# Two-layer transformer trunk with windowed attention, latent attention and gated projections

A Trainium2 kernel in Tile, and a series of changes to it. Each change is traced through the code, then its result is given.

The kernel runs two layers over 512 tokens: a low-rank projection, sliding-window heads, latent-attention heads, tanh gates, and an output projection built from seven block products. Weight work is kept in one list, `stream`, which `fill` and `drain_to` advance between the attention steps, so TensorE has weight matmuls to take there. Operands are split into a high and a low `float32r` part, and `mm3` sums three products of them in a PSUM bank. Most on-chip data lives in 83 `blk` tiles and eight `ps` banks; VectorE and ScalarE evacuate the banks, while GpSimd adds squares and starts the copies that sum weight blocks in DRAM. The framework orders every reader after its writer and gives slots per tag in the order of first writes.

## The inputs

The reference program's inputs, by name, type and shape:

~~~text
x: float32 [1, 512, 2048]
attn_norm_g: float32 [2, 2048]
w_in: float32 [2, 2048, 4032]
swa_sinks: float32 [2, 16]
q_a_norm_g: float32 [2, 384]
kv_a_norm_g: float32 [2, 256]
w_q_b: float32 [2, 384, 1536]
w_kv_b: float32 [2, 256, 2048]
w_out: float32 [2, 2048, 2048]
final_norm_g: float32 [2048]
~~~

## The kernel

This version passes the check below. Parts that the changes do not touch are left out, as marked.

~~~python
from contextlib import ExitStack
import numpy as np
import concourse.bass as bass
import concourse.tile as tile
from concourse import mybir
from concourse.masks import make_identity
from concourse._compat import with_exitstack
F32 = mybir.dt.float32
F32R = mybir.dt.float32r
I32 = mybir.dt.int32
AF = mybir.ActivationFunctionType
ALU = mybir.AluOpType
P = 128
D = 2048
S = 512
L = 2
NB = S // P
KT = D // P
EPS = 1e-6
NEG = -1e30
SWA_H = 16
SWA_D = 64
MLA_H = 8
QLR = 384
KVLR = 256
ROPE = 64
MLA_SCALE = 192 ** -0.5
SLOPES = [2.0 ** (-8.0 * (h + 1) / SWA_H) for h in range(SWA_H)]
NBLK = 83
WBUF = 4
RBUF = 3
AHEAD = 3
SAHEAD = (3, 6, 12)
LAG = 14
FETCH = (4, 6)
STORELAG = 26
TDMA = (3, 3, 4)
NWARM = (512, 512, 128)
RLEAD = 9
RSTEPS = (8, 3)
BLOCKS = {1: (0, 0), 2: (1, 0), 3: (1, 1)}
SUMS = {5: 0, 6: 1, 7: 2, 4: 3}
STAGE = {1: "A", 7: "E", 5: "B", 6: "B", 2: "D", 4: "D", 3: "C"}
FILLS = ([3, 6, 8, 8, 8, 8, 2, 2, 1, 4], [2, 4, 6, 9, 8, 7, 1, 4, 1, 4])
@with_exitstack
def trunk_kernel(ctx: ExitStack, tc, xT, x, g_in, w_lr, w_in, sinks, g_q, g_kv, w_qn, w_qr, w_kv, w_out, g_fin,
                 cos, sin, dist, tri, cmask, qscale, islope, out):
    nc = tc.nc
    const = ctx.enter_context(tc.tile_pool(name="const", bufs=1))
    blkp = ctx.enter_context(tc.tile_pool(name="blkp", bufs=NBLK))
    wp = ctx.enter_context(tc.tile_pool(name="wp", bufs=WBUF))
    small = ctx.enter_context(tc.tile_pool(name="small", bufs=6))
    rp = ctx.enter_context(tc.tile_pool(name="rp", bufs=1))
    dram = ctx.enter_context(tc.tile_pool(name="dram", bufs=1, space=bass.MemoryType.DRAM))
    psum = ctx.enter_context(tc.tile_pool(name="psum", bufs=8, space=bass.MemoryType.PSUM))
    def blk(dt=F32):
        return blkp.tile([P, S], dt, tag="blk", name="blk")
    def bank():
        return psum.tile([P, S], F32, tag="ps", name="ps")
    def sm4(n=NB):
        return small.tile([P, 8], F32, tag="sm", name="sm", bufs=32)[:, :n]
    def load_const(src, shape, name, eng=None):
        t = const.tile(shape, F32, name=name)
        if eng == "held":
            held.append((t, src))
        else:
            (eng or nc.gpsimd).dma_start(t, src)
        return t
    held = []
    g_in_sb = load_const(g_in, [P, L, KT], "g_in_sb", nc.scalar)
    ident = const.tile([P, P], F32, name="ident")
    make_identity(nc, ident)
    ones = const.tile([P, P], F32, name="ones")
    nc.vector.memset(ones, 1.0)
    ones_r = const.tile([P, P], F32R, name="ones_r")
    nc.vector.tensor_copy(ones_r, ones)
    warm = const.tile([P, 1], F32, name="warm")
    nc.scalar.activation(warm, ones[:, 0:1], AF.Tanh)
    wsrc = blk()
    nc.vector.memset(wsrc, 0.0)
    wps = bank()
    for n in NWARM:
        nc.tensor.matmul(wps[:, :n], lhsT=ones, rhs=wsrc[:, :n], start=True, stop=True)
    g_q_sb = load_const(g_q, [P, L, 3], "g_q_sb")
    g_kv_sb = load_const(g_kv, [P, L, 2], "g_kv_sb")
    dist_sb = load_const(dist, [P, 2 * P], "dist_sb", "held")
    cmask_sb = load_const(cmask, [P, S], "cmask_sb", "held")
    tri_sb = load_const(tri, [P, P], "tri_sb", "held")
    cos_sb = load_const(cos, [P, S], "cos_sb", "held")
    sin_sb = load_const(sin, [P, S], "sin_sb", "held")
    qsc_sb = load_const(qscale, [P, 8], "qsc_sb")
    isl_sb = load_const(islope, [P, SWA_H], "isl_sb")
    sink_sb = load_const(sinks.rearrange("(o l) h -> o (l h)", o=1).broadcast_to([P, L * SWA_H]), [P, L * SWA_H], "sink_sb")
    sdiv_sb = const.tile([P, L, SWA_H], F32, name="sdiv_sb")
    nc.vector.tensor_tensor(out=sdiv_sb, in0=sink_sb.rearrange("p (l h) -> p l h", l=L),
                            in1=isl_sb[:, None, :].broadcast_to([P, L, SWA_H]), op=ALU.mult)
    x_scr = dram.tile([S, D], F32, name="x_scr")
    t_scr = [dram.tile([4, 2, 4, P, 1024], F32, name=f"t_scr{l}") for l in range(L)]
    def split(src, hi, lo):
        nc.scalar.copy(hi, src)
        nc.vector.tensor_tensor(out=lo, in0=src, in1=hi.bitcast(F32), op=ALU.subtract)
    def split_scaled(src, g, hi, lo):
        nc.scalar.activation(hi, src, AF.Copy, scale=g)
        nc.vector.scalar_tensor_tensor(out=lo, in0=src, scalar=g, in1=hi.bitcast(F32), op0=ALU.mult, op1=ALU.subtract)
    def mm3(ps, lh, ll, rh, rl, first, last):
        nc.tensor.matmul(ps, lhsT=lh, rhs=rh, start=first, stop=False)
        nc.tensor.matmul(ps, lhsT=lh, rhs=rl, start=False, stop=False)
        nc.tensor.matmul(ps, lhsT=ll, rhs=rh, start=False, stop=last)
    def load_weight(src, n):
        raw = blk()
        nc.sync.dma_start(raw[:, :n], src)
        return raw, n
    def split_weight(rn):
        raw, n = rn
        hi, lo = blk(F32R), blk(F32R)
        split(raw[:, :n], hi[:, :n], lo[:, :n])
        return hi, lo
    def rsqrt(v, n):
        hx = sm4(n)
        nc.vector.tensor_scalar(out=hx, in0=v, scalar1=-0.5, scalar2=None, op0=ALU.mult)
        sh = small.tile([P, 8], I32, tag="shi", name="shi", bufs=2)[:, :n]
# ... lines 122 to 131 left out
        return y
    def token_sums(ps, col, accs, t0=0, n=NB):
        for tb in range(n):
            for i, a in enumerate(accs):
                nc.tensor.matmul(ps[:, col + tb:col + tb + 1], lhsT=a[:, (t0 + tb) * P:(t0 + tb + 1) * P], rhs=ones[:, 0:1],
                                 start=i == 0, stop=i == len(accs) - 1)
    def spread(r, n=NB):
        rh = small.tile([P, NB], F32R, tag="rh", name="rh", bufs=2)[:, :n]
        nc.vector.tensor_copy(rh, r)
        rl = sm4(n)
        nc.vector.tensor_tensor(out=rl, in0=r, in1=rh.bitcast(F32), op=ALU.subtract)
        ps = bank()
        for i, part in enumerate((rh.bitcast(F32), rl)):
            dg = blk(F32R)[:, :n * P]
            nc.vector.tensor_tensor(out=dg.rearrange("p (t c) -> p t c", c=P),
                                    in0=ident[:, None, :].broadcast_to([P, n, P]),
                                    in1=part[:, :, None].broadcast_to([P, n, P]), op=ALU.mult)
            nc.tensor.matmul(ps[:, :n * P], lhsT=ones_r, rhs=dg, start=i == 0, stop=i == 1)
        return ps
    def square_into(acc, src, first):
        if first:
            nc.scalar.activation(acc, src, AF.Square)
        else:
            sq = blk()[:, :src.shape[1]]
            nc.scalar.activation(sq, src, AF.Square)
            nc.gpsimd.tensor_tensor(out=acc, in0=acc, in1=sq, op=ALU.add)
    def mean_rsqrt(accs, t0=0, n=NB):
        ps = bank()
        token_sums(ps, 0, accs, t0, n)
        v = sm4(n)
        nc.vector.tensor_scalar(out=v, in0=ps[:, :n], scalar1=1.0 / D, scalar2=EPS, op0=ALU.mult, op1=ALU.add)
        return rsqrt(v, n)
# ... lines 164 to 172 left out
    class Piece:
        def __init__(self, src, c, tile_):
            self.src, self.c, self.t = src, c, tile_
            self.hl = None
        def load(self):
            o = (self.c % 2) * 512
            if o == 0:
                raw = wp.tile([P, 1024], F32, tag="wraw", name="wraw", bufs=RBUF)
# ... lines 181 to 184 left out
            hi = wp.tile([P, 512], F32R, tag="whi", name="whi")
            lo = wp.tile([P, 512], F32R, tag="wlo", name="wlo")
            split(raw[:, o:o + 512], hi, lo)
            self.hl = (hi, lo)
        def ready(self):
            return all(self.t.acts[self.c * 4 + j] is not None for j in range(4))
# ... lines 191 to 203 left out
        def __init__(self, acts, fin):
            self.acts, self.fin = acts, fin
        def pieces(self, src):
            return [Piece(src, c, self) for c in range(4)]
    class Low:
        n = 1
        ahead = AHEAD
        def __init__(self, l, kt, st, first, last):
            self.l, self.kt, self.st, self.first, self.last = l, kt, st, first, last
        def load(self):
            raw = wp.tile([P, 1024], F32, tag="wraw", name="wraw", bufs=RBUF)
            nc.sync.dma_start(raw[:, :704], w_lr[self.l, self.kt])
            hi, lo, hb, lb = (wp.tile([P, 512], F32R, tag=t, name=t) for t in ("whi", "wlo", "whi", "wlo"))
# ... lines 217 to 221 left out
        def ready(self):
            return self.st["acts"][self.kt] is not None
# ... lines 224 to 236 left out
    class Prod:
        n = 2
        @property
        def ahead(self):
            if self.st.l == L - 1 and self.q in (3, 4):
                return SAHEAD[2]
            return SAHEAD[15 in self.st.ys]
        def __init__(self, st, g, q, k, first, last, toks=(0, 1)):
            self.st, self.g, self.q, self.k, self.first, self.last, self.toks = st, g, q, k, first, last, toks
            self.n = len(toks)
            self.keep = False
        def src(self):
            st, g, kk = self.st, self.g, self.k // 2
            if self.q in BLOCKS:
                a, b = BLOCKS[self.q]
                return w_out[st.l, a, b, g, kk]
            return t_scr[st.l][SUMS[self.q], g, kk]
        def fetch(self):
            o = (self.k % 2) * 512
            self.raw = blk()
            nc.sync.dma_start(self.raw, self.src()[:, o:o + 512])
        def load(self):
# ... lines 259 to 262 left out
            else:
                hi = wp.tile([P, 512], F32R, tag="whi", name="whi")
                lo = wp.tile([P, 512], F32R, tag="wlo", name="wlo")
            split(raw, hi, lo)
            self.hl = (hi, lo)
        def ready(self):
            return (self.q, self.k) in self.st.S
# ... lines 270 to 287 left out
        def __init__(self, st, kt):
            self.st, self.kt = st, kt
        def load(self):
            pass
        def ready(self):
            while late and not all((t, self.kt // 4) in self.st.xt for t in range(NB)):
                late.pop(0)[1]()
            return True
# ... lines 296 to 307 left out
    def later(fn, lag=LAG):
        late.append((pos["n"] + lag, fn))
        late.sort(key=lambda e: e[0])
    def run_late(all_=False):
        while late and (all_ or late[0][0] <= pos["n"]):
            late.pop(0)[1]()
    def sums_after(l, t, n):
        if tlist[l]:
            g = small.tile([P, 1], F32, tag="gate", name="gate", bufs=2)
            tc.keep_in_program_order(nc.gpsimd.tensor_tensor(out=g, in0=t[:, 0:1], in1=t[:, 0:1], op=ALU.add))
        for _ in range(min(n, len(tlist[l]))):
            tc.keep_in_program_order(tlist[l].pop(0)())
    def plan_sums(l):
        def cp(dst, src):
            tlist[l].append(lambda: nc.gpsimd.dma_start(dst, src))
        def add(dst, src):
            tlist[l].append(lambda: nc.gpsimd.dma_start(dst, src, accum_op=ALU.add, max_dma_last_dim=1024))
        t, b = t_scr[l], w_out[l]
        for g in range(2):
            for k2 in range(2):
                two = [(g, k2 * 2 + i) for i in range(2)]
                for c in two:
                    cp(t[(2, *c)], b[(0, 1, *c)])
                    cp(t[(0, *c)], b[(0, 0, *c)])
                for c in two:
                    add(t[(2, *c)], b[(1, 1, *c)])
                    add(t[(0, *c)], b[(0, 1, *c)])
                for c in two:
                    cp(t[(1, *c)], t[(0, *c)])
                for c in two:
                    add(t[(1, *c)], b[(1, 1, *c)])
                for c in two:
                    cp(t[(3, *c)], t[(1, *c)])
                for c in two:
                    add(t[(3, *c)], b[(1, 0, *c)])
    def prefetch(upto):
        l = 0 if pos["i"] < marks.get((0, "out"), 1 << 30) else L - 1
        ahead = FETCH[pos["i"] >= marks.get((l, "gb", 7), 1 << 30)]
        while pos["fetched"] < min(upto + ahead, len(stream)):
            it = stream[pos["fetched"]]
            if isinstance(it, Prod):
                it.fetch()
            pos["fetched"] += 1
        while pos["loaded"] < min(upto, len(stream)):
            stream[pos["loaded"]].load()
            pos["loaded"] += 1
    def fill(n):
        while n > 0 and pos["i"] < len(stream):
            it = stream[pos["i"]]
            if pos["j"] == 0:
                prefetch(pos["i"] + 1 + it.ahead)
            if not it.ready():
                return
            it.step(pos["j"])
            n -= 1
            pos["n"] += 1
            run_late()
            pos["j"] += 1
            if pos["j"] == it.n:
                pos["j"] = 0
                pos["i"] += 1
    def drain_to(index):
        while pos["i"] < index:
            before = (pos["i"], pos["j"])
            fill(1)
            assert (pos["i"], pos["j"]) != before
    class Layer:
        pass
    def new_layer(l):
        st = Layer()
        st.l = l
        st.acts = [None] * KT
        st.low = {"acts": st.acts}
        st.ys, st.s12, st.S, st.want, st.done = {}, {}, {}, [], set()
        st.acc_ps, st.a, st.u, st.v, st.xt, st.ot, st.xv, st.m3 = ({} for _ in range(8))
        st.q, st.ga, st.gb, st.w = {}, {}, {}, {}
        return st
    layers = [new_layer(l) for l in range(L)]
    def kv_fin(st, which):
        def fin(ps):
            t = blk()
            nc.vector.tensor_tensor(out=t, in0=ps, in1=st.R, op=ALU.mult)
            st.kv[which] = t
        return fin
# ... lines 392 to 404 left out
    def gate_fin(st, d, i):
        def fin(ps):
            gz = blk()
            nc.vector.scalar_tensor_tensor(out=gz, in0=ps, scalar=0.5, in1=st.R, op0=ALU.mult, op1=ALU.mult)
            gt = blk()
            nc.scalar.activation(gt, gz, AF.Tanh)
            nc.vector.scalar_tensor_tensor(out=gt, in0=gt, scalar=1.0, in1=gz, op0=ALU.add, op1=ALU.mult)
            d[i] = gt
        return fin
    H = 256
# ... lines 415 to 463 left out
    def put_y(st, j, y):
        if j % 2 == 0:
            nc.vector.tensor_tensor(out=y[:, H:], in0=y[:, :H], in1=y[:, H:], op=ALU.subtract)
        st.ys[j] = y
        build(st)
# ... lines 469 to 480 left out
            def u_():
                nc.vector.tensor_tensor(out=u, in0=ps, in1=st.a[key], op=ALU.add)
            def v_():
                nc.vector.tensor_tensor(out=v, in0=u, in1=v, op=ALU.add)
            def c_():
                nc.vector.tensor_tensor(out=c, in0=st.acc_ps[5, g, s], in1=v, op=ALU.subtract)
                emit(st, 2 + s, 2 + g, c)
            def ux():
                nc.vector.tensor_tensor(out=u, in0=u, in1=st.xv.pop((s, 2 + g)), op=ALU.subtract)
            def vx():
                nc.vector.tensor_tensor(out=v, in0=v, in1=st.xv.pop((2 + s, g)), op=ALU.add)
# ... lines 492 to 511 left out
    def xsrc(st, t, f):
        return (x if st.l == 0 else x_scr)[t * P:(t + 1) * P, f * S:(f + 1) * S]
    def emit(st, t, f, c):
        l = st.l
        if not st.ot:
            st.ss = small.tile([P, 4 * NB], F32, tag="ss", name="ss", bufs=2)
# ... lines 518 to 521 left out
        def store():
            tc.keep_in_program_order(nc.sync.dma_start(x_scr[t * P:(t + 1) * P, f * S:(f + 1) * S], c))
# ... lines 524 to 553 left out
    def finish(st, t):
        s = st.ss[:, t * 4:(t + 1) * 4]
        if t < 2:
# ... lines 557 to 563 left out
            nc.vector.scalar_tensor_tensor(out=r, in0=b, scalar=1.5, in1=y, op0=ALU.add, op1=ALU.mult)
        else:
            v, w, z = sm4(2), sm4(1), sm4(1)
            nc.vector.tensor_tensor(out=v, in0=s[:, 0:2], in1=s[:, 2:4], op=ALU.add)
# ... lines 568 to 570 left out
        def put(f):
            c = st.ot[t, f]
            if f == 3 or t >= 2 and f == 1 or t == 0 and f == 2:
                nc.vector.scalar_tensor_tensor(out=c, in0=c, scalar=r, in1=st.gf[f], op0=ALU.mult, op1=ALU.mult)
            elif f > 0 or t != 1:
                nc.scalar.activation(c, c, AF.Copy, scale=r)
            else:
                nc.vector.tensor_scalar(out=c, in0=c, scalar1=r, scalar2=None, op0=ALU.mult)
            (nc.scalar if t == 1 and f == 2 else nc.sync).dma_start(out[t * P:(t + 1) * P, f * S:(f + 1) * S], c)
        for n, f in enumerate((3, 1, 0, 2)):
            if t < 2:
                put(f)
            else:
                later(lambda f=f: put(f), 2 + 3 * n)
    def out_items(st):
        def seq(g, q, ks, **kw):
            return [Prod(st, g, q, k, k == 0, k == 7, **kw) for k in ks]
        def both(q):
            return [i for k in range(8) for g in range(2) for i in seq(g, q, [k])]
        r = both(1)
        for q in (7, 5, 6, 2, 4):
            if q == 5:
                r += both(q)
                continue
            for g in range(2):
                r += seq(g, q, range(8))
        tail = seq(0, 3, range(8))
        if st.l < L - 1:
            tail += seq(1, 3, range(8))
            for n in range(4):
                for kt in (2 * n, 2 * n + 1):
                    tail.insert(len(tail) - 8 + 2 * n, Trans(layers[st.l + 1], kt))
        else:
            h0, h1 = (seq(1, 3, range(8), toks=(s,)) for s in range(2))
            for a, b in zip(h0, h1):
                a.keep = True
                b.load = (lambda a=a, b=b: setattr(b, "hl", a.hl))
                b.fetch = lambda: None
            tail += h0 + h1
        r += tail
        return r
    for l in range(L):
        st = layers[l]
        for kt in range(KT):
            if l > 0 and kt < 8 and kt % 2 == 1:
                stream += [Trans(st, kt + 7), Trans(st, kt + 8)]
            stream.append(Low(l, kt, st.low, kt == 0, kt == KT - 1))
        marks[l, "low"] = len(stream)
        plan_sums(l)
        st.kv = {}
        for which, t in (("k", 8), ("v", 9)):
            stream += Dense(st.acts, kv_fin(st, which)).pieces(w_in[l, t])
            marks[l, which] = len(stream)
        order = [("q", 0)]
        for i in range(8):
            if i < 7:
                order.append(("q", i + 1))
            order += [("ga", i), ("gb", i)]
        for kind, i in order:
            fin = q_fin(st, i) if kind == "q" else gate_fin(st, getattr(st, kind), i)
            t = {"q": i, "ga": 10 + i, "gb": 18 + i}[kind]
            stream += Dense(st.acts, fin).pieces(w_in[l, t])
            marks[l, kind, i] = len(stream)
        stream += out_items(st)
        marks[l, "out"] = len(stream)
    def low_rank(st):
        l = st.l
        ps = st.low["ps"]
        craw, accs = [], []
        for i in range(5):
# ... lines 641 to 643 left out
            if i in (0, 3):
                a = blk()
                accs.append(a)
                nc.scalar.activation(a, ps[i], AF.Square)
            else:
                square_into(accs[-1], ps[i], False)
        krp = ps[5]
        kra, krb = blk(), blk()
        nc.scalar.copy(kra[0:64], krp[64:128])
        nc.vector.tensor_tensor(out=kra[0:64], in0=krp[0:64], in1=kra[0:64], op=ALU.add)
        yield
        fps = bank()
        token_sums(fps, 0, accs[0:1])
        token_sums(fps, NB, accs[1:2])
        v8, w8, f8r = sm4(8), sm4(8), sm4(8)
        nc.vector.tensor_tensor(out=v8.rearrange("p (a t) -> p a t", a=2),
                                in0=fps[:, :8].rearrange("p (a t) -> p a t", a=2),
                                in1=st.r2[:, None, :].broadcast_to([P, 2, NB]), op=ALU.mult)
        nc.vector.tensor_scalar(out=w8[:, :4], in0=v8[:, :4], scalar1=1.0 / QLR, scalar2=EPS, op0=ALU.mult, op1=ALU.add)
        nc.vector.tensor_scalar(out=w8[:, 4:], in0=v8[:, 4:], scalar1=1.0 / KVLR, scalar2=EPS, op0=ALU.mult, op1=ALU.add)
        f8 = rsqrt(w8, 8)
        nc.vector.tensor_tensor(out=f8r.rearrange("p (a t) -> p a t", a=2), in0=f8.rearrange("p (a t) -> p a t", a=2),
                                in1=st.r[:, None, :].broadcast_to([P, 2, NB]), op=ALU.mult)
        yield
        chat = []
        fps = [spread(f8r[:, a * NB:(a + 1) * NB]) for a in range(2)]
        for a, (idx, gs) in enumerate(((range(3), g_q_sb), (range(3, 5), g_kv_sb))):
            fp = fps[a]
            for n, i in enumerate(idx):
                c = craw[i]
                nc.vector.scalar_tensor_tensor(out=c, in0=c, scalar=gs[:, l, n:n + 1], in1=fp, op0=ALU.mult, op1=ALU.mult)
                hi, lo = blk(F32R), blk(F32R)
                split(c, hi, lo)
                chat.append((hi, lo))
        st.qhat, st.kvhat = chat[:3], chat[3:]
        nc.vector.tensor_tensor(out=kra[0:64], in0=kra[0:64], in1=st.R[0:64], op=ALU.mult)
        nc.scalar.copy(krb[0:32], kra[32:64])
        nc.scalar.copy(krb[32:64], kra[0:32])
        nc.vector.tensor_tensor(out=krb[0:64], in0=krb[0:64], in1=sin_sb[0:64], op=ALU.mult)
        nc.vector.tensor_tensor(out=kra[0:64], in0=kra[0:64], in1=cos_sb[0:64], op=ALU.mult)
        nc.vector.tensor_tensor(out=kra[0:64], in0=kra[0:64], in1=krb[0:64], op=ALU.add)
        krh, krl = blk(F32R), blk(F32R)
# ... lines 686 to 725 left out
    def swa_scores(st, p, e):
# ... lines 727 to 731 left out
        for hb in range(2):
# ... lines 733 to 748 left out
            for qb, n, o, pt in todo:
# ... lines 750 to 753 left out
                nc.vector.tensor_tensor_reduce(out=pt, in0=o, in1=bias, scale=1.0,
                                               scalar=sdiv_sb[:, l, h:h + 1], op0=ALU.add, op1=ALU.max,
                                               accum_out=mx[:, qb:qb + 1])
                pv.append(pt)
        return pv, mx, pr
    def swa_softmax(st, p, e, pm):
# ... lines 760 to 762 left out
        nc.vector.tensor_scalar(out=nb, in0=mx, scalar1=-SLOPES[h], scalar2=None, op0=ALU.mult)
        for qb in range(NB):
            nc.scalar.activation(pv[qb], pv[qb], AF.Exp, bias=nb[:, qb:qb + 1], scale=SLOPES[h],
                                 accum_out=sm[:, qb:qb + 1])
# ... lines 767 to 772 left out
        nc.vector.tensor_tensor(out=c[:, 2 * P:].rearrange("p (q c) -> p q c", c=P), in0=both[:, :, 0, :],
                                in1=both[:, :, 1, :], op=ALU.add)
        nc.scalar.activation(c[:, :P], pv[0], AF.Copy, scale=rc[:, 0:1])
        c3 = c[:, P:].rearrange("p (q c) -> p q c", c=P)
        nc.vector.tensor_tensor(out=c3, in0=c3, in1=rc[:, 1:, None].broadcast_to([P, 3, P]), op=ALU.mult)
        return c
    def swa_transpose(cs, j, aside):
        tp = bank()
        for n in range(4):
            qb, e = 2 * j + n // 2, n % 2
            nc.tensor.transpose(tp[:, n * P:(n + 1) * P], cs[e][:, qb * P:(qb + 1) * P], identity=ident)
        ch, cl, oh, ol = (blk(F32R) for _ in range(4))
        split(tp, ch, cl)
        for whole, own in ((ch, oh), (cl, ol)):
            if aside:
                nc.gpsimd.affine_select(out=own.rearrange("p (n c) -> p n c", c=P),
                                        in_=whole.bitcast(F32).rearrange("p (n c) -> p n c", c=P),
                                        pattern=[[0, 4], [1, P]], channel_multiplier=-1, base=0,
                                        compare_op=ALU.is_ge, fill=0.0)
                continue
            nc.vector.tensor_tensor(out=own.rearrange("p (n c) -> p n c", c=P),
                                    in0=whole.bitcast(F32).rearrange("p (n c) -> p n c", c=P),
                                    in1=tri_sb[:, None, :].broadcast_to([P, 4, P]), op=ALU.mult)
        return (oh, ol), (ch, cl)
    def swa_av(st, p, j, pt, yt):
        g = p // 4
        own, whole = pt[j]
        av = bank()
        jobs = []
        for q2 in range(2):
            qb = 2 * j + q2
            w = slice(q2 * 256, (q2 + 1) * 256)
            jobs += [(st.VD, qb, t_, w) for t_ in own]
            if qb > 0:
                jobs += [(st.VS, qb - 1, t_, w) for t_ in whole]
        for n, (v, kb, t_, w) in enumerate(jobs):
            nc.tensor.matmul(av[:, w], lhsT=v[kb // 2][:, (kb % 2) * 2 + g, :], rhs=t_[:, w],
                             start=n == 0, stop=n == len(jobs) - 1, skip_group_check=True)
        tmp = blk()
        nc.scalar.copy(tmp[0:64], av[64:128])
        a4 = av[0:64].rearrange("p (q e c) -> p q e c", e=2, c=P)
        t4 = tmp[0:64].rearrange("p (q e c) -> p q e c", e=2, c=P)
        for e in range(2):
            o = yt[e * 64:e * 64 + 64, j * 256:(j + 1) * 256].rearrange("p (q c) -> p q c", c=P)
            nc.vector.tensor_tensor(out=o, in0=a4[:, :, e, :], in1=t4[:, :, e, :], op=ALU.add)
    def mla_weights(st, h):
        l, hp = st.l, h // 2
        raw = {}
        if h % 2 == 0:
            raw["qr"] = load_weight(w_qr[l, hp], 384)
        raw["qn"] = load_weight(w_qn[l, h], 384)
        if h % 2 == 0:
            raw["k"] = load_weight(w_kv[l, 0, hp], 512)
            raw["v"] = load_weight(w_kv[l, 1, hp], 512)
        for n, rn in raw.items():
            yield
            st.w[n] = split_weight(rn)
    def mla_rope(st):
        rh, rl = st.w["qr"]
        ps = bank()
        for k in range(3):
            mm3(ps, rh[:, k * P:(k + 1) * P], rl[:, k * P:(k + 1) * P], st.qhat[k][0], st.qhat[k][1], k == 0, k == 2)
        sw, ro = blk(), blk()
        for a in range(4):
            b = a ^ 1
            nc.scalar.copy(sw[a * 32:(a + 1) * 32], ps[b * 32:(b + 1) * 32])
        nc.vector.tensor_tensor(out=ro, in0=ps, in1=cos_sb, op=ALU.mult)
        nc.vector.tensor_tensor(out=sw, in0=sw, in1=sin_sb, op=ALU.mult)
        nc.vector.tensor_tensor(out=ro, in0=ro, in1=sw, op=ALU.add)
        st.qrs = []
        for e in range(2):
            t = blk(F32R)
            o, x_ = e * 64, (1 - e) * 64
            nc.scalar.copy(t[o:o + 64], ro[o:o + 64])
            nc.vector.tensor_tensor(out=t[x_:x_ + 64], in0=ro[o:o + 64], in1=t[o:o + 64].bitcast(F32), op=ALU.subtract)
            st.qrs.append(t)
    def mla_values(st, t2):
        vh, vl = st.w["v"]
        if t2 == 0:
            st.vtok = []
        ps = bank()
        for tb in range(2):
            t = slice((t2 * 2 + tb) * P, (t2 * 2 + tb + 1) * P)
            for k in range(2):
                mm3(ps[:, tb * 256:(tb + 1) * 256], st.kvhat[k][0][:, t], st.kvhat[k][1][:, t],
                    vh[:, k * 256:(k + 1) * 256], vl[:, k * 256:(k + 1) * 256], k == 0, k == 1)
        hi, lo = blk(F32R), blk(F32R)
        split(ps, hi, lo)
        st.vtok.append((hi, lo))
    def mla_q(st):
        nh, nl = st.w["qn"]
        ps = bank()
        for k in range(3):
            c = slice(k * P, (k + 1) * P)
            mm3(ps, nh[:, c], nl[:, c], st.qhat[k][0], st.qhat[k][1], k == 0, k == 2)
        qh, ql = blk(F32R), blk(F32R)
        split(ps, qh, ql)
        return qh, ql
    def mla_k(st, e):
        kw = st.w["k"]
        ps = bank()
        for k in range(2):
            c = slice(k * 256 + e * P, k * 256 + (e + 1) * P)
            mm3(ps, kw[0][:, c], kw[1][:, c], st.kvhat[k][0], st.kvhat[k][1], k == 0, k == 1)
        kh, kl = blk(F32R), blk(F32R)
        split(ps, kh, kl)
        k0 = blk(F32R)
        split(ps[:, :P], k0[:, :P], k0[:, P:2 * P])
        return kh, kl, k0
    def mla_proj(st, h, f):
        if h % 2 == 0:
            mla_rope(st)
            fill(f)
        q = mla_q(st)
        fill(f)
        k = mla_k(st, h % 2)
        if h % 2 == 0:
            fill(f)
            mla_values(st, 0)
            fill(f)
            mla_values(st, 1)
        return q + k
    def mla_scores(st, h, qk, e):
        qh, ql, kh, kl, k0 = qk
        krh, krl, kr0 = st.kr
        qr = st.qrs[e]
        mx = sm4()
        pa, pb, pc = blk(), blk(), blk()
        pv = [pa[:, :128], pb[:, :256], pa[:, 128:512], pc]
        for qb in range(NB):
            n = (qb + 1) * P
            c = slice(qb * P, (qb + 1) * P)
            if qb == 0:
                o = bank()[:, :2 * P]
                nc.tensor.matmul(o, lhsT=qh[:, c], rhs=k0[:, :2 * P], start=True, stop=False)
                nc.tensor.matmul(o, lhsT=qr[:, c], rhs=kr0[:, :2 * P], start=False, stop=False)
                nc.tensor.matmul(o[:, :P], lhsT=ql[:, c], rhs=k0[:, :P], start=False, stop=True)
                nc.vector.tensor_tensor(out=pv[0], in0=o[:, :P], in1=cmask_sb[:, S - P:], op=ALU.add)
                nc.vector.tensor_tensor_reduce(out=pv[0], in0=o[:, P:], in1=pv[0], scale=1.0, scalar=-3e38,
                                               op0=ALU.add, op1=ALU.max, accum_out=mx[:, 0:1])
                continue
            o = bank()[:, :n]
            mm3(o, qh[:, c], ql[:, c], kh[:, :n], kl[:, :n], True, False)
            nc.tensor.matmul(o, lhsT=qr[:, c], rhs=krh[:, :n], start=False, stop=False)
            nc.tensor.matmul(o, lhsT=qr[:, c], rhs=krl[:, :n], start=False, stop=True)
            nc.vector.tensor_tensor_reduce(out=pv[qb], in0=o, in1=cmask_sb[:, S - n:], scale=1.0, scalar=-3e38,
                                           op0=ALU.add, op1=ALU.max, accum_out=mx[:, qb:qb + 1])
        return pv, mx
    def mla_softmax(pm):
        pv, mx = pm
        nb, sm, rc = (sm4() for _ in range(3))
        nc.vector.tensor_scalar(out=nb, in0=mx, scalar1=-MLA_SCALE, scalar2=None, op0=ALU.mult)
        for qb in range(NB):
            nc.scalar.activation(pv[qb], pv[qb], AF.Exp, bias=nb[:, qb:qb + 1], scale=MLA_SCALE,
                                 accum_out=sm[:, qb:qb + 1])
        nc.vector.reciprocal(rc, sm)
        for qb in range(NB):
            if qb % 2:
                nc.scalar.activation(pv[qb], pv[qb], AF.Copy, scale=rc[:, qb:qb + 1])
            else:
                nc.vector.tensor_scalar(out=pv[qb], in0=pv[qb], scalar1=rc[:, qb:qb + 1], scalar2=None, op0=ALU.mult)
        return pv
    def mla_transpose(pv):
        r = {}
        for bank_ in ((0,), (1, 3), (2,)):
            tp = bank()
            off = 0
            spans = []
            for kb in bank_:
                for qb in range(kb, NB):
                    nc.tensor.transpose(tp[:, off + (qb - kb) * P:off + (qb - kb + 1) * P],
                                        pv[qb][:, kb * P:(kb + 1) * P], identity=ident)
                spans.append((kb, off, (NB - kb) * P))
                off += (NB - kb) * P
            th, tl = blk(F32R), blk(F32R)
            split(tp[:, :off], th[:, :off], tl[:, :off])
            for kb, o_, w in spans:
                r[kb] = (th[:, o_:o_ + w], tl[:, o_:o_ + w])
        return r
    def mla_av(st, h, vtok, pt):
        e = h % 2
        av = bank()
        for n, kb in enumerate((0, 1, 3, 2)):
            vh_, vl_ = vtok[kb // 2]
            c = slice((kb % 2) * 256 + e * P, (kb % 2) * 256 + (e + 1) * P)
            mm3(av[:, kb * P:], vh_[:, c], vl_[:, c], pt[kb][0], pt[kb][1], n == 0, n == 3)
        return av
    def gated(av, gt):
        y = blk()
        nc.vector.tensor_tensor(out=y, in0=av, in1=gt, op=ALU.mult)
        return y
    layers[0].acc = blk()
    def load_x(kt):
        xt = blk()
        nc.sync.dma_start(xt, xT[:, kt, :])
        hi, lo = blk(F32R), blk(F32R)
        split_scaled(xt, g_in_sb[:, 0, kt:kt + 1], hi, lo)
        layers[0].acts[kt] = (hi, lo)
        return xt
    for kt in range(KT):
        xt = load_x(kt)
        if kt < 2:
            prefetch(kt + 1)
        elif kt % 2:
            drain_to(kt // 2)
        square_into(layers[0].acc, xt, kt == 0)
        if kt >= 6 and held:
            t, s = held.pop()
            tc.keep_in_program_order(nc.gpsimd.dma_start(t, s))
    for l in range(L):
        st = layers[l]
        def residual_rms():
            if l == 0:
                r = mean_rsqrt([st.acc])
            else:
                s = layers[l - 1].ss.rearrange("p (t f) -> p t f", f=4)
                s2, s1, v = sm4(8), sm4(), sm4()
                s2v = s2.rearrange("p (t f) -> p t f", f=2)
                nc.vector.tensor_tensor(out=s2v, in0=s[:, :, 0:2], in1=s[:, :, 2:4], op=ALU.add)
                nc.vector.tensor_tensor(out=s1, in0=s2v[:, :, 0], in1=s2v[:, :, 1], op=ALU.add)
                nc.vector.tensor_scalar(out=v, in0=s1, scalar1=1.0 / D, scalar2=EPS, op0=ALU.mult, op1=ALU.add)
                r = rsqrt(v, NB)
            fill(RSTEPS[l])
            rps = spread(r)
            st.R = rp.tile([P, S], F32, tag="R", name="R")
            nc.scalar.copy(st.R, rps)
            st.r = r
            st.r2 = sm4()
            nc.vector.tensor_tensor(out=st.r2, in0=r, in1=r, op=ALU.mult)
# ... lines 1002 to 1008 left out
        if l == 0:
            fill(4)
            residual_rms()
        drain_to(marks[l, "k"])
        swa_kv(st)
        next(wg)
        fill(4)
        next(lr)
        drain_to(marks[l, "v"])
        next(wg)
        fill(4)
        swa_v(st)
        fill(2)
        next(lr, None)
        next(wg)
        fill(3)
        next(wg)
        fill(3)
        next(wg, None)
        drain_to(marks[l, "q", 0])
        fill(4)
        qk = mla_proj(st, 0, 3)
        fill(2)
        for i in range(8):
            e2 = i % 2
            F = FILLS[e2]
            wg = mla_weights(st, i + 1) if i < 7 else iter(())
            next(wg, None)
            pm0 = swa_scores(st, i, 0)
            sums_after(l, pm0[1], TDMA[0])
            fill(F[0])
            pm1 = swa_scores(st, i, 1)
            sums_after(l, pm1[1], TDMA[1])
            c0 = swa_softmax(st, i, 0, pm0)
            fill(F[1])
            c1 = swa_softmax(st, i, 1, pm1)
            mpm = mla_scores(st, i, qk, e2)
            sums_after(l, mpm[1], TDMA[2])
            vtok = st.vtok
            fill(F[2])
            if i < 7:
                mla_softmax(mpm)
                pt = [swa_transpose((c0, c1), j, False) for j in range(2)]
                fill(F[3] + F[4])
            else:
                pt = [swa_transpose((c0, c1), 0, True)]
                fill(1)
                pt.append(swa_transpose((c0, c1), 1, True))
                mla_softmax(mpm)
                fill(F[3] + F[4] - 1)
            next(wg, None)
            yt = blk()
            swa_av(st, i, 0, pt, yt)
            fill(F[5] if i < 7 else 2)
            next(wg, None)
            swa_av(st, i, 1, pt, yt)
            drain_to(marks[l, "ga", i])
            y = blk()
            nc.vector.tensor_tensor(out=y, in0=yt, in1=st.ga.pop(i), op=ALU.mult)
            put_y(st, 2 * i, y)
            fill(F[6] if i < 7 else F[6] + F[5] - 2)
            next(wg, None)
            mpt = mla_transpose(mpm[0])
            fill(F[7])
            next(wg, None)
            if i < 7:
                qk = mla_proj(st, i + 1, F[8])
                fill(F[9])
            av = mla_av(st, i, vtok, mpt)
            drain_to(marks[l, "gb", i])
            put_y(st, 2 * i + 1, gated(av, st.gb.pop(i)))
            st.q.pop(i)
        if l == L - 1:
            st.gf = []
            for f in range(4):
                t = blk()
                nc.sync.dma_start(t, g_fin[f * S:(f + 1) * S].rearrange("(o c) -> o c", o=1).broadcast_to([P, S]))
                st.gf.append(t)
            for t, f in ((0, 2), (1, 2), (0, 3), (1, 3), (2, 1), (3, 1)):
                xt = blk()
                nc.sync.dma_start(xt, xsrc(st, t, f))
                st.xv[t, f] = xt
        drain_to(marks[l, "out"])
        if l == L - 1:
            run_late(True)
def _constants():
    f = np.float32
    inv = (10000.0 ** (-np.arange(0, ROPE, 2) / ROPE)).astype(f)
    ang = (np.arange(S, dtype=f)[:, None] * inv[None, :]).astype(f).astype(np.float64)
    c, s = np.cos(ang).astype(f).T, np.sin(ang).astype(f).T
    cos = np.concatenate([c, c, c, c], 0)
    sin = np.concatenate([-s, s, -s, s], 0)
    qi = np.arange(P)[:, None]
    ki = np.arange(2 * P)[None, :]
    delta = P + qi - ki
    dist = np.where((delta >= 0) & (delta < P), -delta, NEG).astype(f)
    tri = (np.arange(P)[:, None] <= np.arange(P)[None, :]).astype(f)
    cm = np.zeros((P, S), f)
    cm[:, S - P:] = np.where(np.arange(P)[None, :] <= qi, 0.0, NEG)
# ... lines 1108 to 1112 left out
    isl = np.broadcast_to((1.0 / sl).astype(f), (P, SWA_H))
    return {"cos": cos, "sin": sin, "dist": dist, "tri": tri, "cmask": cm, "qscale": qs, "islope": np.ascontiguousarray(isl)}
def _layout(x, attn_norm_g, w_in, swa_sinks, q_a_norm_g, kv_a_norm_g, w_q_b, w_kv_b, w_out, final_norm_g):
    c = np.ascontiguousarray
    def tiles(w):
        n = w.shape[2] // P
        return c(w.reshape(L, 2, 8, P, n, P).transpose(0, 4, 1, 3, 2, 5).reshape(L, n, 2, P, 8 * P))
    full = np.concatenate([w_in[:, :, :2304], w_in[:, :, 3008:]], axis=2)
    wq = w_q_b.reshape(L, 3, P, 8, 192)
    qn = wq[..., :128].transpose(0, 3, 2, 1, 4).reshape(L, 8, P, 384)
    qr = wq[..., 128:].reshape(L, 3, P, 4, 2, 64).transpose(0, 3, 2, 1, 4, 5).reshape(L, 4, P, 384)
    kv = w_kv_b.reshape(L, 2, P, 4, 2, 2, 128).transpose(0, 5, 3, 2, 1, 4, 6).reshape(L, 2, 4, P, 512)
    wo = w_out.reshape(L, 2, 4, 2, P, 2, 2, 512).transpose(0, 1, 5, 6, 2, 4, 3, 7).reshape(L, 2, 2, 2, 4, P, 1024)
    return {
        "xT": c(x.reshape(S, KT, P).transpose(2, 1, 0)),
        "x": c(x.reshape(S, D)),
        "g_in": c(attn_norm_g.reshape(L, KT, P).transpose(2, 0, 1)),
        "w_lr": c(w_in[:, :, 2304:3008].reshape(L, KT, P, 704)),
        "w_in": tiles(full),
        "sinks": c(swa_sinks),
        "g_q": c(q_a_norm_g.reshape(L, 3, P).transpose(2, 0, 1)),
        "g_kv": c(kv_a_norm_g.reshape(L, 2, P).transpose(2, 0, 1)),
        "w_qn": c(qn),
        "w_qr": c(qr),
        "w_kv": c(kv),
        "w_out": c(wo),
        "g_fin": c(final_norm_g),
    }
def kernel(**inputs):
    import concourse.bacc as bacc
    from concourse.bass_utils import run_bass_kernel_spmd
    arrays = _layout(**{k: np.asarray(v) for k, v in inputs.items()})
    arrays.update(_constants())
    nc = bacc.Bacc("TRN2", target_bir_lowering=False, num_devices=1)
    feed, args = {}, []
    for name, a in arrays.items():
        feed[f"in_{name}"] = a
        args.append(nc.dram_tensor(f"in_{name}", a.shape, mybir.dt.from_np(a.dtype), kind="ExternalInput").ap())
    out = nc.dram_tensor("out_x", (S, D), F32, kind="ExternalOutput").ap()
    with tile.TileContext(nc) as tc:
        trunk_kernel(tc, *args, out)
    r = run_bass_kernel_spmd(nc, [feed], core_ids=[0])
    y = r.results[0]["out_x"]
    return np.ascontiguousarray(y).reshape(1, S, D)
~~~

## The check

Each version is built for the chip and then run in the instruction-level simulator with its race detector on. The run must end, and the outputs must be finite and agree with the reference within bounds. A version can fail by a data race (a PSUM bank conflict among them), a semaphore race, a deadlock, NaN or inf, wrong values, a read of memory that it has not written, or a refusal by the build. The simulator fills memory that was never written with NaN and refuses most reads of bytes that still belong to an earlier tile. Tile gives a tile its slot at its first write; tiles of one tag take their slots in the order in which the code first writes them, while other ready work may be reordered; a deadlock over slots is found when the kernel is built.

## Change 1, to the kernel above

~~~diff
--- before.py
+++ after.py
@@ -666,9 +666,8 @@
                                 in1=st.r[:, None, :].broadcast_to([P, 2, NB]), op=ALU.mult)
         yield
         chat = []
-        fps = [spread(f8r[:, a * NB:(a + 1) * NB]) for a in range(2)]
         for a, (idx, gs) in enumerate(((range(3), g_q_sb), (range(3, 5), g_kv_sb))):
-            fp = fps[a]
+            fp = spread(f8r[:, a * NB:(a + 1) * NB])
             for n, i in enumerate(idx):
                 c = craw[i]
                 nc.vector.scalar_tensor_tensor(out=c, in0=c, scalar=gs[:, l, n:n + 1], in1=fp, op0=ALU.mult, op1=ALU.mult)
~~~

In `low_rank`, each of the two `spread` calls on `f8r` moves into the loop over `g_q_sb` and `g_kv_sb`, so the second is written after the first group's `chat` tiles. Two things are to be checked: whether every `blk` and `ps` tile in the new first-write order gets a slot without a circular wait, and whether the second half of `f8r` is intact when the second `spread` reads it.

The second `spread` takes two `dg` blocks and one bank. In the text it now follows three passes of the inner loop, which write six `chat` blocks. At its `dg` writes the section holds six plus two of these blocks; after the last pass it holds ten `chat` blocks, in either order. No `fill` stands in this section, so no stream tile enters between. Each `dg` is freed by the matmul written right behind it, whose only slot of its own is a bank.

For banks, `fp` of the first group has its last reader in the third `scalar_tensor_tensor`, ahead of the second `spread`. One of the two banks is needed at a time where the list `fps` needed both, and their order is unchanged. Neither tag's demand rises, so no wait turns back on itself.

`f8r` is written once, before the `yield`. The code between the two reads writes `c`, `hi`, `lo`, `rh`, `rl`, `dg` and `ps`, all tiles of their own. `f8r` keeps its `sm` slot until its last reader, so not before the second `spread` has read it, and columns 4 to 7 arrive intact.

Verdict: it passes the check.

Result: the version passed the check.

## Change 2, to the kernel above

This one passes the check and is taken as given; later changes start from it.

~~~diff
--- before.py
+++ after.py
@@ -35,7 +35,7 @@
 FETCH = (4, 6)
 STORELAG = 26
 TDMA = (3, 3, 4)
-NWARM = (512, 512, 128)
+NWARM = 3
 RLEAD = 9
 RSTEPS = (8, 3)
 BLOCKS = {1: (0, 0), 2: (1, 0), 3: (1, 1)}
@@ -61,12 +61,8 @@
         return small.tile([P, 8], F32, tag="sm", name="sm", bufs=32)[:, :n]
     def load_const(src, shape, name, eng=None):
         t = const.tile(shape, F32, name=name)
-        if eng == "held":
-            held.append((t, src))
-        else:
-            (eng or nc.gpsimd).dma_start(t, src)
+        (eng or nc.gpsimd).dma_start(t, src)
         return t
-    held = []
     g_in_sb = load_const(g_in, [P, L, KT], "g_in_sb", nc.scalar)
     ident = const.tile([P, P], F32, name="ident")
     make_identity(nc, ident)
@@ -79,15 +75,15 @@
     wsrc = blk()
     nc.vector.memset(wsrc, 0.0)
     wps = bank()
-    for n in NWARM:
-        nc.tensor.matmul(wps[:, :n], lhsT=ones, rhs=wsrc[:, :n], start=True, stop=True)
+    for _ in range(NWARM):
+        nc.tensor.matmul(wps, lhsT=ones, rhs=wsrc, start=True, stop=True)
     g_q_sb = load_const(g_q, [P, L, 3], "g_q_sb")
     g_kv_sb = load_const(g_kv, [P, L, 2], "g_kv_sb")
-    dist_sb = load_const(dist, [P, 2 * P], "dist_sb", "held")
-    cmask_sb = load_const(cmask, [P, S], "cmask_sb", "held")
-    tri_sb = load_const(tri, [P, P], "tri_sb", "held")
-    cos_sb = load_const(cos, [P, S], "cos_sb", "held")
-    sin_sb = load_const(sin, [P, S], "sin_sb", "held")
+    dist_sb = load_const(dist, [P, 2 * P], "dist_sb")
+    cmask_sb = load_const(cmask, [P, S], "cmask_sb")
+    tri_sb = load_const(tri, [P, P], "tri_sb")
+    cos_sb = load_const(cos, [P, S], "cos_sb")
+    sin_sb = load_const(sin, [P, S], "sin_sb")
     qsc_sb = load_const(qscale, [P, 8], "qsc_sb")
     isl_sb = load_const(islope, [P, SWA_H], "isl_sb")
     sink_sb = load_const(sinks.rearrange("(o l) h -> o (l h)", o=1).broadcast_to([P, L * SWA_H]), [P, L * SWA_H], "sink_sb")
@@ -597,9 +593,8 @@
         tail = seq(0, 3, range(8))
         if st.l < L - 1:
             tail += seq(1, 3, range(8))
-            for n in range(4):
-                for kt in (2 * n, 2 * n + 1):
-                    tail.insert(len(tail) - 8 + 2 * n, Trans(layers[st.l + 1], kt))
+            for n, kt in enumerate(range(8)):
+                tail.insert(len(tail) - 8 + n, Trans(layers[st.l + 1], kt))
         else:
             h0, h1 = (seq(1, 3, range(8), toks=(s,)) for s in range(2))
             for a, b in zip(h0, h1):
@@ -612,8 +607,8 @@
     for l in range(L):
         st = layers[l]
         for kt in range(KT):
-            if l > 0 and kt < 8 and kt % 2 == 1:
-                stream += [Trans(st, kt + 7), Trans(st, kt + 8)]
+            if l > 0 and kt < 8:
+                stream.append(Trans(st, kt + 8))
             stream.append(Low(l, kt, st.low, kt == 0, kt == KT - 1))
         marks[l, "low"] = len(stream)
         plan_sums(l)
@@ -976,9 +971,6 @@
         elif kt % 2:
             drain_to(kt // 2)
         square_into(layers[0].acc, xt, kt == 0)
-        if kt >= 6 and held:
-            t, s = held.pop()
-            tc.keep_in_program_order(nc.gpsimd.dma_start(t, s))
     for l in range(L):
         st = layers[l]
         def residual_rms():
@@ -1046,27 +1038,22 @@
             sums_after(l, mpm[1], TDMA[2])
             vtok = st.vtok
             fill(F[2])
-            if i < 7:
-                mla_softmax(mpm)
-                pt = [swa_transpose((c0, c1), j, False) for j in range(2)]
-                fill(F[3] + F[4])
-            else:
-                pt = [swa_transpose((c0, c1), 0, True)]
-                fill(1)
-                pt.append(swa_transpose((c0, c1), 1, True))
-                mla_softmax(mpm)
-                fill(F[3] + F[4] - 1)
+            mla_softmax(mpm)
+            pt = [swa_transpose((c0, c1), 0, i == 7)]
+            fill(F[3])
+            pt.append(swa_transpose((c0, c1), 1, i == 7))
+            fill(F[4])
             next(wg, None)
             yt = blk()
             swa_av(st, i, 0, pt, yt)
-            fill(F[5] if i < 7 else 2)
+            fill(F[5])
             next(wg, None)
             swa_av(st, i, 1, pt, yt)
             drain_to(marks[l, "ga", i])
             y = blk()
             nc.vector.tensor_tensor(out=y, in0=yt, in1=st.ga.pop(i), op=ALU.mult)
             put_y(st, 2 * i, y)
-            fill(F[6] if i < 7 else F[6] + F[5] - 2)
+            fill(F[6])
             next(wg, None)
             mpt = mla_transpose(mpm[0])
             fill(F[7])
~~~

## Change 3, on top of change 2

~~~diff
--- before.py
+++ after.py
@@ -779,12 +779,6 @@
         ch, cl, oh, ol = (blk(F32R) for _ in range(4))
         split(tp, ch, cl)
         for whole, own in ((ch, oh), (cl, ol)):
-            if aside:
-                nc.gpsimd.affine_select(out=own.rearrange("p (n c) -> p n c", c=P),
-                                        in_=whole.bitcast(F32).rearrange("p (n c) -> p n c", c=P),
-                                        pattern=[[0, 4], [1, P]], channel_multiplier=-1, base=0,
-                                        compare_op=ALU.is_ge, fill=0.0)
-                continue
             nc.vector.tensor_tensor(out=own.rearrange("p (n c) -> p n c", c=P),
                                     in0=whole.bitcast(F32).rearrange("p (n c) -> p n c", c=P),
                                     in1=tri_sb[:, None, :].broadcast_to([P, 4, P]), op=ALU.mult)
~~~

The `aside` branch of `swa_transpose` is removed, so the last head pair also masks with a `tri_sb` multiply on the Vector engine instead of `affine_select` on GpSimd. Two things are to be checked: whether the `tri_sb` product keeps and zeroes the same elements of `oh` and `ol`, and whether the `blk` slots and engine queues admit the moved work without a circular wait.

The removed call uses `pattern=[[0, 4], [1, P]]`, `channel_multiplier=-1`, `base=0` and `compare_op=ALU.is_ge`. In each of the four blocks it keeps column c on partition p where c - p >= 0 and fills 0.0 elsewhere. `tri` is `np.arange(P)[:, None] <= np.arange(P)[None, :]`, which is 1 where p <= c and 0 elsewhere. Four transposes write all 512 columns of `tp`, so `whole` holds finite softmax parts. A product with 1.0 leaves a part as it is, and a product with 0 gives zero. The same elements survive in `oh` and `ol`.

The tiles are still `ch`, `cl`, `oh` and `ol`, first written in that order, so no `blk` slot is taken sooner or kept for another reader. For the last head pair only the writer of `oh` and `ol` changes engine.

Each multiply waits for its `whole` (`ch` from ScalarE or `cl` from VectorE), the load of `tri_sb`, and its slot. `tri_sb` has its own `const` slot, and `ch`, `cl` and `tri_sb` are all written earlier in the text. The readers in `swa_av` come later, so nothing ahead of the multiply waits for it, and the head pairs with i < 7 already run the same multiply.

Verdict: it passes the check.

Result: the version passed the check.

## Change 4, on top of change 2

~~~diff
--- before.py
+++ after.py
@@ -43,7 +43,7 @@
 STAGE = {1: "A", 7: "E", 5: "B", 6: "B", 2: "D", 4: "D", 3: "C"}
 FILLS = ([3, 6, 8, 8, 8, 8, 2, 2, 1, 4], [2, 4, 6, 9, 8, 7, 1, 4, 1, 4])
 @with_exitstack
-def trunk_kernel(ctx: ExitStack, tc, xT, x, g_in, w_lr, w_in, sinks, g_q, g_kv, w_qn, w_qr, w_kv, w_out, g_fin,
+def trunk_kernel(ctx: ExitStack, tc, xT, x, g_in, w_lr, w_in, sinks, g_q, g_kv, w_qn, w_qr, w_kv, w_v, w_out, g_fin,
                  cos, sin, dist, tri, cmask, qscale, islope, out):
     nc = tc.nc
     const = ctx.enter_context(tc.tile_pool(name="const", bufs=1))
@@ -817,10 +817,13 @@
             raw["qr"] = load_weight(w_qr[l, hp], 384)
         raw["qn"] = load_weight(w_qn[l, h], 384)
         if h % 2 == 0:
-            raw["k"] = load_weight(w_kv[l, 0, hp], 512)
-            raw["v"] = load_weight(w_kv[l, 1, hp], 512)
+            raw["k"] = load_weight(w_kv[l, hp], 512)
+        if h % 4 == 0:
+            for k in range(2):
+                raw["v", k] = load_weight(w_v[l, h // 4, k], 512)
         for n, rn in raw.items():
-            yield
+            if n != ("v", 1):
+                yield
             st.w[n] = split_weight(rn)
     def mla_rope(st):
         rh, rl = st.w["qr"]
@@ -841,16 +844,13 @@
             nc.scalar.copy(t[o:o + 64], ro[o:o + 64])
             nc.vector.tensor_tensor(out=t[x_:x_ + 64], in0=ro[o:o + 64], in1=t[o:o + 64].bitcast(F32), op=ALU.subtract)
             st.qrs.append(t)
-    def mla_values(st, t2):
-        vh, vl = st.w["v"]
-        if t2 == 0:
+    def mla_values(st, tb):
+        if tb == 0:
             st.vtok = []
         ps = bank()
-        for tb in range(2):
-            t = slice((t2 * 2 + tb) * P, (t2 * 2 + tb + 1) * P)
-            for k in range(2):
-                mm3(ps[:, tb * 256:(tb + 1) * 256], st.kvhat[k][0][:, t], st.kvhat[k][1][:, t],
-                    vh[:, k * 256:(k + 1) * 256], vl[:, k * 256:(k + 1) * 256], k == 0, k == 1)
+        t = slice(tb * P, (tb + 1) * P)
+        for k in range(2):
+            mm3(ps, st.kvhat[k][0][:, t], st.kvhat[k][1][:, t], st.w["v", k][0], st.w["v", k][1], k == 0, k == 1)
         hi, lo = blk(F32R), blk(F32R)
         split(ps, hi, lo)
         st.vtok.append((hi, lo))
@@ -1108,7 +1108,8 @@
     wq = w_q_b.reshape(L, 3, P, 8, 192)
     qn = wq[..., :128].transpose(0, 3, 2, 1, 4).reshape(L, 8, P, 384)
     qr = wq[..., 128:].reshape(L, 3, P, 4, 2, 64).transpose(0, 3, 2, 1, 4, 5).reshape(L, 4, P, 384)
-    kv = w_kv_b.reshape(L, 2, P, 4, 2, 2, 128).transpose(0, 5, 3, 2, 1, 4, 6).reshape(L, 2, 4, P, 512)
+    kv = w_kv_b.reshape(L, 2, P, 4, 2, 2, 128)[..., 0, :].transpose(0, 3, 2, 1, 4, 5).reshape(L, 4, P, 512)
+    vv = w_kv_b.reshape(L, 2, P, 2, 4, 2, 128)[..., 1, :].transpose(0, 3, 1, 2, 4, 5).reshape(L, 2, 2, P, 512)
     wo = w_out.reshape(L, 2, 4, 2, P, 2, 2, 512).transpose(0, 1, 5, 6, 2, 4, 3, 7).reshape(L, 2, 2, 2, 4, P, 1024)
     return {
         "xT": c(x.reshape(S, KT, P).transpose(2, 1, 0)),
@@ -1122,6 +1123,7 @@
         "w_qn": c(qn),
         "w_qr": c(qr),
         "w_kv": c(kv),
+        "w_v": c(vv),
         "w_out": c(wo),
         "g_fin": c(final_norm_g),
     }
~~~

Value weights move to a new `w_v` input with four heads to a tile, and `mla_values` now fills one tile per token block, while `mla_proj` and `mla_av` stay as they were. Two things are to be checked: whether `vtok[kb // 2]` with `mla_av`'s column slice selects head `h`'s values for key block `kb`, and whether the `mla_values` calls in `mla_proj` cover every token block `mla_av` reads.

`w_v[l, h // 4, k]` has 512 columns, 128 for each of four heads. The new `mla_values(st, tb)` fills its whole bank from one token block, `slice(tb * P, (tb + 1) * P)`. One `vtok` entry is thus token block `tb` for four heads. `mla_av` still reads `vtok[kb // 2]` at column `(kb % 2) * 256 + e * P`, which belongs to an entry of two token blocks by two heads.

Take h = 0, so e = 0. For kb = 0 it reads block 0, head 0, which is right. For kb = 1 it reads `vtok[0]` at column 256: block 0 of head 2 instead of block 1 of head 0. For kb = 2 it reads `vtok[1]` at column 0, which is token block 1. For h = 2, even kb = 0 takes head 0's columns.

`mla_proj` calls only `mla_values(st, 0)` and `mla_values(st, 1)`, and `NB` is 4. Tokens 256 to 511 never get values in `vtok`, though `pt[2]` and `pt[3]` weight them. Every tile is written and every index is in range, so no unwritten read or range error shows the fault, and attention runs over the wrong values.

Verdict: it gives wrong values.

Result: the version gave wrong values.

~~~text
output 0 (1, 512, 2048): relative error 1.159e+00 (under 2e-2 is asked for); farthest at (0, 228, 17): -10.042195320129395 for 37.10142135620117
~~~
